# Two-layer hybrid mixer with retention, Fourier and pooling branches and adaptive normalization

A Trainium2 kernel in Tile, and a series of changes to it. Each change is traced through the code, then its result is given.

The kernel runs two layers over 512 tokens, keeping matrix precision by splitting F32 operands into F32R high and low parts that `mm3` multiplies in three matmuls. `stream` walks the weight blocks two k-tiles at a time: raw loads four chunks ahead, splits two chunks ahead, products into `acc` tiles of a five-slot PSUM pool. Smaller steps (retention heads, Fourier maps, pooling windows) are queued in `mix` and traced between products, with the three-slot `mx` PSUM tag; adaptive-norm products other than layer 0's shift and scale run on VectorE through the `bg` queue. Most intermediates share tag `g` of pool `gp` with 40 slots. Tile inserts all semaphores, and `manual_schedule` holds the PE to the order of the code.

## The inputs

The reference program's inputs, by name, type and shape:

~~~text
x: float32 [1, 256, 2048]
c: float32 [1, 2048]
ctx: float32 [1, 256, 2048]
c_ctx: float32 [2048]
w_ada: float32 [2, 2048, 6144]
b_ada: float32 [2, 6144]
norm_g: float32 [2, 2048]
w_in: float32 [2, 2048, 12288]
w_fourier: float32 [2, 4, 128, 128]
w_pool: float32 [2, 4, 128, 128]
pool_scale: float32 [2, 512]
ret_decay_logit: float32 [2, 2, 8]
w_up_fourier: float32 [2, 512, 2048]
w_up_pool: float32 [2, 512, 2048]
w_up_ret: float32 [2, 1024, 2048]
w_out: float32 [2, 2048, 2048]
final_norm_g: float32 [2048]
~~~

## The kernel

This version passes the check below. Parts that the changes do not touch are left out, as marked.

~~~python
import math
from collections import deque
from contextlib import ExitStack
import numpy as np
import concourse.bass as bass
import concourse.tile as tile
from concourse import mybir
from concourse._compat import with_exitstack
F32 = mybir.dt.float32
F32R = mybir.dt.float32r
BF16 = mybir.dt.bfloat16
AF = mybir.ActivationFunctionType
ALU = mybir.AluOpType
AX = mybir.AxisListType
PSUM = bass.MemoryType.PSUM
P = 128
D = 2048
KT = D // P
DEPTH = 2
NTOK = 512
SEQ = 256
HEADS = 8
DK = 128
EPS = 1e-6
QSCALE = DK ** -0.5
C_FX, C_FG, C_PX, C_PG = 0, 512, 1024, 1536
C_Q, C_K, C_V, C_RG, C_MG = 2048, 3072, 4096, 5120, 6144
V_BADA = 0
V_G = V_BADA + DEPTH * 48
V_PS = V_G + DEPTH * KT
V_C = V_PS + DEPTH * 4
V_LG = V_C + KT * 2
V_N = V_LG + DEPTH * 16
@with_exitstack
def hybrid_kernel(ctx: ExitStack, tc: tile.TileContext, a: dict, out: bass.AP):
    nc = tc.nc
    V, S, T, G = nc.vector, nc.scalar, nc.tensor, nc.gpsimd
    n_name = [0]
    def nm(s):
        n_name[0] += 1
        return f"{s}_{n_name[0]}"
    const = ctx.enter_context(tc.tile_pool(name="const", bufs=1))
    st = ctx.enter_context(tc.tile_pool(name="st", bufs=1))
    hm = ctx.enter_context(tc.tile_pool(name="hm", bufs=2 * KT))
    sm = ctx.enter_context(tc.tile_pool(name="sm", bufs=8))
    accp = ctx.enter_context(tc.tile_pool(name="accp", bufs=5, space=PSUM))
    mxp = ctx.enter_context(tc.tile_pool(name="mxp", bufs=3, space=PSUM))
    def acc():
        return accp.tile([P, 512], F32, tag="acc", name=nm("acc"))
    def mx():
        return mxp.tile([P, 512], F32, tag="mx", name=nm("mx"))
    def gen(dtype=F32):
        return gp.tile([P, 512], dtype, tag="g", name=nm("g"))
    def hmt(dtype=F32R):
        return hm.tile([P, 512], dtype, tag="hm", name=nm("hm"))
    ident = const.tile([P, P], F32, name="ident")
    vec = const.tile([P, V_N], F32, name="vec")
    nc.sync.dma_start(out=vec, in_=a["vecs"])
    nc.gpsimd.dma_start(out=ident, in_=a["c_ident"])
    cw = const.tile([P, 4], F32, name="cw")
    nc.gpsimd.dma_start(out=cw, in_=a["c_w"])
    ones = const.tile([P, P], F32, name="ones")
    V.memset(ones, 1.0)
    ones_r = const.tile([P, P], F32R, name="ones_r")
    S.activation(ones_r, ones, AF.Copy)
    epst = const.tile([P, 1], F32, name="epst")
    V.memset(epst, EPS)
    sc = const.tile([P, KT, 2], F32, name="sc")
    S.activation(sc.rearrange("p k s -> p (k s)"), vec[:, V_C:V_C + 2 * KT], AF.Silu)
    b1 = const.tile([P, DEPTH, KT], F32, name="b1")
# ... lines 71 to 73 left out
    lg = const.tile([P, DEPTH, 2, 8], F32, name="lg")
    wst = const.tile([P, DEPTH, 2, 2, 8], F32, name="wst")
    def decay_constants():
        nlg = DEPTH * 16
        lgx = vec[:, V_LG:V_LG + nlg]
        lgf = lg.rearrange("p l d h -> p (l d h)")
        def tiny(name):
            return sm.tile([P, nlg], F32, tag="tiny", name=nm(name))
        t_abs, t_e, t_d, t_s, t_s2, t_p = (tiny("t") for _ in range(6))
        V.tensor_scalar(t_abs, lgx, -1.0, None, op0=ALU.mult)
        V.tensor_tensor(t_abs, t_abs, lgx, op=ALU.max)
        yield
        S.activation(t_e, t_abs, AF.Exp, scale=-1.0)
        yield
        V.tensor_scalar(t_d, t_e, 2.0, None, op0=ALU.add)
        V.reciprocal(t_d, t_d)
        yield
        V.tensor_tensor(t_s, t_e, t_d, op=ALU.mult)
        yield
        V.tensor_tensor(t_s2, t_s, t_s, op=ALU.mult)
        yield
        V.tensor_scalar(t_p, t_s2, 2.0 / 17.0, 2.0 / 15.0, op0=ALU.mult, op1=ALU.add)
        for c in (13, 11, 9, 7, 5, 3, 1):
            V.tensor_tensor(t_p, t_p, t_s2, op=ALU.mult)
            yield
            V.tensor_scalar(t_p, t_p, 2.0 / c, None, op0=ALU.add)
            yield
        V.tensor_tensor(t_p, t_p, t_s, op=ALU.mult)
        yield
        V.tensor_scalar(lgf, lgx, 0.0, None, op0=ALU.min)
        V.tensor_tensor(lgf, lgf, t_p, op=ALU.subtract)
        yield
        for l in range(DEPTH):
            for t in range(2):
                for d in range(2):
                    V.tensor_scalar(wst[:, l, t, d, :], lg[:, l, d, :], cw[:, 2 * t + d:2 * t + d + 1], None, op0=ALU.mult)
        wstf = wst.rearrange("p l t d h -> p (l t d h)")
        S.activation(wstf, wstf, AF.Exp)
        yield
        V.tensor_scalar(wstf, wstf, QSCALE, None, op0=ALU.mult)
    gs = [const.tile([P, KT, 2], F32, name=f"gs{l}") for l in range(DEPTH)]
    sh = [const.tile([P, KT, 2], F32, name=f"sh{l}") for l in range(DEPTH)]
    def mm3(ps, A, B, first, last):
        (ah, al), (bh, bl) = A, B
        T.matmul(ps, ah, bh, start=first, stop=False)
        T.matmul(ps, ah, bl, start=False, stop=False)
        T.matmul(ps, al, bh, start=False, stop=last)
    def wview(name, l, c0, width):
        return a[name][l].rearrange("(k p) c -> p k c", p=P)[:, :, c0:c0 + width]
    bg = deque()
    class Steps:
        def __init__(self):
            self.q, self.now, self.free, self.pace = deque(), 0.0, 0.0, 1.0
        def append(self, fn, gap=2.0, after=5.0):
            self.q.append((fn, gap, self.now + after))
        def passed(self, us):
            self.now += us
            while self.q and self.now >= max(self.free, self.q[0][2]):
                fn, gap, ready = self.q.popleft()
                self.free = max(self.free, ready) + gap * self.pace
                fn()
        def flush(self):
            while self.q:
                self.q.popleft()[0]()
    mix = Steps()
    class Block:
        def __init__(self, wsrc, nkt, width, units, act, done, before=None, keep=None):
            self.wsrc, self.nkt, self.width, self.units, self.act, self.done = wsrc, nkt, width, units, act, done
            self.before, self.keep = before, keep
            self.ps = None
        def load(self, k0):
            if self.keep and self.keep[k0] is not None:
                return None
            raw = st.tile([P, 2, 512], F32, tag="raw", bufs=4, name=nm("raw"))
            nc.sync.dma_start(out=raw[:, :, 0:self.width], in_=self.wsrc[:, k0:k0 + 2, :])
            return raw
        def split(self, k0, raw):
            if raw is None:
                return self.keep[k0]
            if self.keep is None:
                hi = st.tile([P, 2, 512], F32R, tag="whi", bufs=3, name=nm("whi"))
                lo = st.tile([P, 2, 512], F32R, tag="wlo", bufs=3, name=nm("wlo"))
                w = self.width
                S.activation(hi[:, :, 0:w], raw[:, :, 0:w], AF.Copy)
                V.tensor_tensor(lo[:, :, 0:w], raw[:, :, 0:w], hi[:, :, 0:w].bitcast(F32), op=ALU.subtract)
                return [(hi[:, kk, :], lo[:, kk, :]) for kk in range(2)]
            parts = []
            for kk in range(2):
                hi, lo = hmt(), gen(F32R)
                S.activation(hi, raw[:, kk, :], AF.Copy)
                V.tensor_tensor(lo, raw[:, kk, :], hi.bitcast(F32), op=ALU.subtract)
                parts.append((hi, lo))
            self.keep[k0] = parts
            return parts
        def products(self, k0, w):
            last = k0 + 2 == self.nkt
            if k0 == 0:
                if self.before:
                    self.before()
                self.ps = [None] * len(self.units)
            for u, (kind, c0, t0, n) in enumerate(self.units):
                if k0 == 0:
                    self.ps[u] = acc()
                ps = self.ps[u][:, 0:n]
                for kk in range(2):
                    kt = k0 + kk
                    wh, wl = w[kk]
                    if kind == "T":
                        mm3(ps, self.act(kt, t0, P), (wh[:, c0:c0 + n], wl[:, c0:c0 + n]), kt == 0, last and kk == 1)
                    else:
                        mm3(ps, (wh[:, c0:c0 + P], wl[:, c0:c0 + P]), self.act(kt, t0, n), kt == 0, last and kk == 1)
                if last:
                    self.done(u, self.ps[u])
                mix.passed(6 * n / 2400)
    def stream(blocks):
        chunks = [(b, k0) for b in blocks for k0 in range(0, b.nkt, 2)]
        n = len(chunks)
        raws, parts = {}, {}
        def ahead(i):
            if i < n:
                raws[i] = chunks[i][0].load(chunks[i][1])
        def prepare(i):
            if i < n:
                parts[i] = chunks[i][0].split(chunks[i][1], raws.pop(i))
        for i in range(4):
            ahead(i)
        for i in range(2):
            prepare(i)
        yield
        for i in range(n):
            prepare(i + 2)
            ahead(i + 4)
            chunks[i][0].products(chunks[i][1], parts.pop(i))
            if i % 8 in (1, 3, 5, 6, 7) and bg:
                bg.popleft()()
    h = [None] * KT
    with tc.tile_pool(name="start", bufs=1) as sp:
        sc32 = sp.tile([P, KT, 32], F32, tag="sc32", name="sc32")
        V.memset(sc32, 0.0)
        V.tensor_copy(sc32[:, :, 0:2], sc)
        wada = a["w_ada"][0].rearrange("(k p) c -> p k c", p=P)
        NF = 3
        width = 512 + NF * P
        wa, w0, wsp = {}, {}, []
        def load_ada(kb):
            for i in range(2):
                for q in range(2):
                    n = 2 * kb + (i if q else 0)
                    tag, bufs = (("raw", 4) if n % 3 < 2 else ("bgraw", 2)) if i == q else (("whi", 3) if i else ("wlo", 3))
                    w = st.tile([P, 2, 512], F32, tag=tag, bufs=bufs, name=nm("wa")).rearrange("p a (b c) -> p (a b) c", c=P)
                    nc.sync.dma_start(out=w, in_=wada[:, 8 * q:8 * q + 8, i * D + kb * P:i * D + (kb + 1) * P])
                    wa[kb, i, q] = w
        def load_first(kb):
            raw = sp.tile([P, 2, width], F32, tag="w0", bufs=2, name=nm("w0"))
            nc.sync.dma_start(out=raw[:, :, 0:512], in_=wview("w_in", 0, C_V, 512)[:, kb:kb + 2, :])
            nc.sync.dma_start(out=raw[:, :, 512:], in_=wview("w_in", 0, C_RG, NF * P)[:, kb:kb + 2, :])
            w0[kb], w0[kb + 1] = raw[:, 0, :], raw[:, 1, :]
        def first_products(kb, units):
            (whi, wlo), (hh, hl) = wsp[kb], h[kb]
            first, last = kb == 0, kb == KT - 1
            for u in units:
                if u < 4:
                    ts_ = slice(u * P, (u + 1) * P)
                    mm3(v0_acc[u], (hh[:, ts_], hl[:, ts_]), (whi[:, 0:512], wlo[:, 0:512]), first, last)
                else:
                    cs_ = slice(512 + (u - 4) * P, 512 + (u - 3) * P)
                    mm3(rg_acc[u - 4], (whi[:, cs_], wlo[:, cs_]), h[kb], first, last)
        def ada(kb):
            both = mx()
            ps = both[:, 0:2 * P]
            for i in range(2):
                for kt in range(KT):
                    g4 = kt % 4
                    T.matmul(ps[32 * g4:32 * g4 + 32, i * P:(i + 1) * P], sc32[:, kt, :], wa[kb, i, kt // 8][:, kt % 8, :],
                             start=kt < 4, stop=kt >= KT - 4, tile_position=(0, 32 * g4))
            asb = sp.tile([P, 2 * P], F32, tag="asb", bufs=2, name=nm("asb"))
            V.tensor_copy(asb, ps)
            return both[:, 2 * P:], asb
        decays = decay_constants()
        xn = []
        for t in range(4):
            src = a["ctx"] if t < 2 else a["x"]
            xt = [hmt(F32) for _ in range(4)]
            for j in range(4):
                nc.sync.dma_start(out=xt[j], in_=src[0, (t % 2) * P:(t % 2 + 1) * P, 512 * j:512 * j + 512])
            xn.append(xt)
        load_ada(0)
        load_first(0)
        load_ada(1)
        xnT = sp.tile([P, KT, 512], F32, tag="xnT", name="xnT")
        def normalize(t):
            ss = sm.tile([P, 4], F32, tag="sst", name=nm("ss"))
            for j in range(4):
                junk = sp.tile([P, 512], BF16, tag="junk", bufs=2, name=nm("junk"))
                S.activation(junk, xn[t][j], AF.Square, accum_out=ss[:, j:j + 1])
            rs = sm.tile([P, 1], F32, tag="rs", name=nm("rs"))
            V.tensor_reduce(rs, ss, axis=AX.X, op=ALU.add)
            S.activation(rs, rs, AF.Sqrt, scale=1.0 / D, bias=epst)
            V.reciprocal(rs, rs)
            for j in range(4):
                V.tensor_scalar(xn[t][j], xn[t][j], rs, None, op0=ALU.mult)
        def transposed_in(t):
            for q4 in range(4):
                pt = mx() if q4 % 2 else acc()
                for i in range(4):
                    T.transpose(pt[:, i * P:(i + 1) * P], xn[t][q4][:, i * P:(i + 1) * P], ident)
                eng = V.tensor_copy if q4 == 1 else S.copy
                eng(xnT[:, 4 * q4:4 * q4 + 4, t * P:(t + 1) * P], pt.rearrange("p (k c) -> p k c", k=4))
        for t in range(5):
            if t < 4:
                normalize(t)
            if t:
                transposed_in(t - 1)
        started = ada(0)
        v0_acc = [acc() for _ in range(4)]
        rg_acc = [acc(), mx(), mx()]
        for kb in range(KT):
            if kb % 2 == 0 and kb + 2 < KT:
                load_first(kb + 2)
            if kb + 2 < KT:
                load_ada(kb + 2)
            pst, asb = started if kb == 0 else ada(kb)
            if kb:
                first_products(kb - 1, range(2))
            for i in range(2):
                T.transpose(pst[:, i * P:(i + 1) * P], asb[:, i * P:(i + 1) * P], ident)
            red = sm.tile([P, 2, 2], F32, tag="red", name=nm("red"))
            V.tensor_reduce(red, pst.rearrange("p (i g r) -> p i r g", i=2, g=4)[:, :, 0:2, :], axis=AX.X, op=ALU.add)
            V.tensor_scalar(sh[0][:, kb, :], red[:, 0, :], vec[:, V_BADA + kb:V_BADA + kb + 1], None, op0=ALU.add)
            V.tensor_scalar(gs[0][:, kb, :], red[:, 1, :], b1[:, 0, kb:kb + 1], vec[:, V_G + kb:V_G + kb + 1], op0=ALU.add, op1=ALU.mult)
            h32 = sp.tile([P, 512], F32, tag="h32", bufs=2, name=nm("h32"))
            for s in range(2):
                V.tensor_scalar(h32[:, s * SEQ:(s + 1) * SEQ], xnT[:, kb, s * SEQ:(s + 1) * SEQ],
                                gs[0][:, kb, s:s + 1], sh[0][:, kb, s:s + 1], op0=ALU.mult, op1=ALU.add)
            hh, hl = hmt(), hmt()
            S.activation(hh, h32, AF.Copy)
            V.tensor_tensor(hl, h32, hh.bitcast(F32), op=ALU.subtract)
            h[kb] = (hh, hl)
            whi = sp.tile([P, width], F32R, tag="w0h", bufs=3, name=nm("w0h"))
            wlo = sp.tile([P, width], F32R, tag="w0l", bufs=3, name=nm("w0l"))
            S.activation(whi, w0[kb], AF.Copy)
            V.tensor_tensor(wlo, w0[kb], whi.bitcast(F32), op=ALU.subtract)
            wsp.append((whi, wlo))
            if kb:
                first_products(kb - 1, range(2, 4 + NF))
            for _ in range(2):
                next(decays, None)
        first_products(KT - 1, range(4 + NF))
        for _ in decays:
            pass
    gp = ctx.enter_context(tc.tile_pool(name="gp", bufs=40))
    g = gen
    def split(src, n=512, new=gen):
        if n <= 256:
            both = new(F32R)
            hh, hl = both[:, 0:256], both[:, 256:]
        else:
            hh, hl = new(F32R), new(F32R)
        S.activation(hh[:, 0:n], src[:, 0:n], AF.Copy)
        V.tensor_tensor(hl[:, 0:n], src[:, 0:n], hh[:, 0:n].bitcast(F32), op=ALU.subtract)
        return hh, hl
    gates = {}
    def bg_chunk(l, cols, vecs, finish):
        accs, raws = {}, {}
        todo = [(ci, c0, k0) for ci, c0 in enumerate(cols) for k0 in range(0, KT, 2)]
        def load(i):
            if i < len(todo):
                _, c0, k0 = todo[i]
                raws[i] = st.tile([P, 2, 512], F32, tag="bgraw", bufs=2, name=nm("bgraw"))
                nc.gpsimd.dma_start(out=raws[i], in_=wview("w_ada", l, c0, 512)[:, k0:k0 + 2, :])
        def unit(i):
            ci, _, k0 = todo[i]
            def run():
                if i == 0:
                    load(0)
                load(i + 1)
                raw = raws.pop(i)
                for kk in range(2):
                    for v in vecs:
                        s = sc[:, k0 + kk, v:v + 1]
                        if k0 + kk == 0:
                            accs[ci, v] = st.tile([P, 512], F32, tag="bga", bufs=4, name=nm("bga"))
                            V.tensor_scalar(accs[ci, v], raw[:, kk, :], s, None, op0=ALU.mult)
                        else:
                            V.scalar_tensor_tensor(accs[ci, v], raw[:, kk, :], s, accs[ci, v], op0=ALU.mult, op1=ALU.add)
            return run
        bg.extend(unit(i) for i in range(len(todo)))
        bg.append(lambda: None)
        bg.append(lambda: mix.append(lambda: finish(accs)))
    def bg_gate(l, j, vecs):
        c0 = 2 * D + 512 * j
        def finish(accs):
            bt = g()
            nc.gpsimd.dma_start(out=bt, in_=a["b_ada"][l, c0:c0 + 512].partition_broadcast(P))
            parts = {v: split(accs[0, v]) for v in vecs}
            def total(v):
                ps = mx()
                for i, part in enumerate(parts[v]):
                    T.matmul(ps, ones_r, part, start=i == 0, stop=i == 1)
                gt = g()
                V.tensor_tensor(gt, ps, bt, op=ALU.add)
                gates[l, v, j] = gt
            for v in vecs:
                mix.append(lambda v=v: total(v))
        bg_chunk(l, [c0], vecs, finish)
    def bg_mod(l, j):
        def finish(accs):
            ps = mx()
            for i in range(2):
                for v in range(2):
                    q = 2 * i + v
                    T.matmul(ps[32 * q:32 * q + 32, :], ones[:, 0:32], accs[i, v], start=True, stop=True, tile_position=(0, 32 * q))
            sb = g()
            S.copy(sb, ps)
            def spread():
                pt = mx()
                for i in range(4):
                    T.transpose(pt[:, i * P:(i + 1) * P], sb[:, i * P:(i + 1) * P], ident)
                vw = pt.rearrange("p (k i v r) -> p k i v r", k=4, i=2, v=2)
                ks = slice(4 * j, 4 * j + 4)
                o = V_BADA + 48 * l + 4 * j
                V.tensor_tensor(sh[l][:, ks, :], vw[:, :, 0, :, 0], vec[:, o:o + 4].unsqueeze(2).to_broadcast([P, 4, 2]), op=ALU.add)
                V.tensor_tensor(gs[l][:, ks, :], vw[:, :, 1, :, 0], b1[:, l, ks].unsqueeze(2).to_broadcast([P, 4, 2]), op=ALU.add)
                og = V_G + KT * l + 4 * j
                V.tensor_tensor(gs[l][:, ks, :], gs[l][:, ks, :], vec[:, og:og + 4].unsqueeze(2).to_broadcast([P, 4, 2]), op=ALU.mult)
            mix.append(spread)
        bg_chunk(l, [512 * j, D + 512 * j], (0, 1), finish)
    xres, h1 = {}, {}
    def layer(l):
        last = l == DEPTH - 1
        tok0, ntok = (0, NTOK) if not last else (SEQ, SEQ)
        seqs = (0, 1) if not last else (1,)
        tiles = (0, 1, 2, 3) if not last else (2, 3)
        blocks = []
        def hact(kt, t0, n):
            if l == 0:
                return tuple(x[:, t0:t0 + n] for x in h[kt])
            s, o = divmod(t0, SEQ)
            return tuple(x[:, o:o + n] for x in h1[kt, s])
        def flat(tiles_):
            return lambda kt, t0, n: tuple(x[:, t0:t0 + n] for x in tiles_[kt])
        def tblock(c0, tls, done):
            blocks.append(Block(wview("w_in", l, c0, 512), KT, 512, [("T", 0, t * P, 512) for t in tls], hact, lambda u, ps: done(tls[u], ps)))
        def fblock(c0, n, done):
            blocks.append(Block(wview("w_in", l, c0, n * P), KT, n * P, [("F", i * P, tok0, ntok) for i in range(n)], hact, done))
        def start_at_block(fn):
            i = len(blocks)
            def attach():
                old = blocks[i].before
                blocks[i].before = (lambda: (old(), fn())) if old else fn
            later.append(attach)
        later = []
        def blocks_pace(i):
            later.append(lambda: setattr(blocks[i], "before", lambda: setattr(mix, "pace", 0.65)))
        def silu(ps):
            o = g()
            S.activation(o[:, 0:ntok], ps[:, 0:ntok], AF.Silu)
            return o
        def evac(ps):
            o = g()
            S.copy(o, ps)
            return o
        cst = {}
        def retention_constants():
            for n in ("rope", "dpos", "dneg", "dcr"):
                cst[n] = g()
                nc.gpsimd.dma_start(out=cst[n], in_=a["c_" + n])
        rope_r = {}
        def rope_a(src, t):
            rope4 = cst["rope"].rearrange("p (t k c) -> p t k c", t=2, k=2)
            o, r2 = src[t], g()
            pv = o.rearrange("p (h f x c) -> p h f x c", h=4, f=2, x=2)
            rv = r2.rearrange("p (h f x c) -> p h f x c", h=4, f=2, x=2)
            sv = rope4[:, t - 2, 1, :].rearrange("p (f x c) -> p f x c", f=2, x=2)
            for x in range(2):
                G.tensor_tensor(rv[:, :, :, x, :], pv[:, :, :, 1 - x, :], sv[:, :, x, :].unsqueeze(1).to_broadcast([P, 4, 2, 32]), op=ALU.mult)
            rope_r[t] = r2
        def rope_b(src, t):
            rope4 = cst["rope"].rearrange("p (t k c) -> p t k c", t=2, k=2)
            o = src[t]
            ov = o.rearrange("p (h c) -> p h c", h=4)
            V.tensor_tensor(ov, ov, rope4[:, t - 2, 0, :].unsqueeze(1).to_broadcast([P, 4, P]), op=ALU.mult)
            V.tensor_tensor(o, o, rope_r.pop(t), op=ALU.add)
        silu_r, o_r, y_r = {}, {}, {}
        def gated(hd):
            if hd in silu_r and hd in o_r:
                yt, sr = o_r.pop(hd), silu_r.pop(hd)
                def product():
                    V.tensor_tensor(yt[:, 0:ntok], yt[:, 0:ntok], sr[:, 0:ntok], op=ALU.mult)
                def parts():
                    y_r[hd] = split(yt, ntok)
                mix.append(product, gap=0.8, after=0)
                mix.append(parts, gap=0.8, after=0)
        class Half:
            def __init__(self, half):
                self.half = half
                self.v, self.k, self.q = {}, {}, {}
                self.kT, self.qT, self.st, self.dec, self.at = {}, {}, {}, {}, {}
                self.osb, self.sq = {}, {}
            def v_done(self, t, ps):
                self.v[t] = evac(ps)
# ... lines 475 to 516 left out
            def heads_T(self, src, tls, dst, hd):
                n = len(tls) * P
                pt = mx()
                for i, t in enumerate(tls):
                    T.transpose(pt[:, i * P:(i + 1) * P], src[t][:, hd * P:(hd + 1) * P], ident)
                dst[hd] = g()
                S.copy(dst[hd][:, 0:n], pt[:, 0:n])
            def decayed(self, d):
                self.kd = []
                for t in range(2):
                    o = g()
                    V.tensor_tensor(o.rearrange("p (h c) -> p h c", h=4), self.k[t].rearrange("p (h c) -> p h c", h=4),
                                    wst[:, l, t, d, 4 * self.half:4 * self.half + 4].unsqueeze(2).to_broadcast([P, 4, P]), op=ALU.mult)
                    self.kd.append(o)
            def state(self, d):
                ps = mx()
                for hh in range(4):
                    c = slice(hh * P, (hh + 1) * P)
                    for t in range(2):
                        T.matmul(ps[:, c], self.kd[t][:, c], self.v[t][:, c], start=t == 0, stop=t == 1)
                self.st[d] = evac(ps)
            def decays_a(self, hh):
                hd = 4 * self.half + hh
                lf, lb = lg[:, l, 0, hd:hd + 1], lg[:, l, 1, hd:hd + 1]
                E, qd = g(), g()
                V.tensor_scalar(E, cst["dpos"], lf, None, op0=ALU.mult)
                V.scalar_tensor_tensor(E, cst["dneg"], lb, E, op0=ALU.mult, op1=ALU.add)
                S.activation(qd[:, 0:SEQ], cst["dcr"][:, 0:SEQ], AF.Exp, scale=lf)
                S.activation(qd[:, SEQ:], cst["dcr"][:, SEQ:], AF.Exp, scale=lb)
                S.activation(E, E, AF.Exp)
                self.dec[hh] = E, qd
            def decays_b(self, hh):
                E, qd = self.dec[hh]
                for jt in range(2):
                    dd = E[:, jt * 384:jt * 384 + P]
                    G.tensor_tensor(dd, dd, ident, op=ALU.add)
                q0 = SEQ - tok0
                qv = self.qT[hh][:, q0:q0 + SEQ]
                qd3 = qd.rearrange("p (d i) -> p d i", d=2)
                G.tensor_tensor(qd3, qd3, qv.unsqueeze(1).to_broadcast([P, 2, SEQ]), op=ALU.mult)
            def scores(self, hh):
                E = self.dec[hh][0]
                for s in seqs:
                    ps = mx()
                    qs = self.qT[hh][:, s * SEQ - tok0:s * SEQ - tok0 + SEQ]
                    for jt in range(2):
                        k0 = s * SEQ + jt * P
                        T.matmul(ps[:, jt * SEQ:(jt + 1) * SEQ], self.kT[hh][:, k0:k0 + P], qs, start=True, stop=True)
                    self.at[hh, s] = g()
                    V.scalar_tensor_tensor(self.at[hh, s], ps, QSCALE, E, op0=ALU.mult, op1=ALU.mult)
            def attend(self, hh):
                c = slice(hh * P, (hh + 1) * P)
                qd = self.dec.pop(hh)[1]
                po = mx()
                for s in seqs:
                    o = po[:, s * SEQ - tok0:s * SEQ - tok0 + SEQ]
                    at = self.at.pop((hh, s))
                    for jt in range(2):
                        T.matmul(o, self.v[2 * s + jt][:, c], at[:, jt * SEQ:(jt + 1) * SEQ], start=jt == 0, stop=jt == 1 and s == 0)
                    if s == 1:
                        for d in range(2):
# ... lines 578 to 581 left out
            def squares(self, hh):
                osb, o2 = self.osb[hh]
                G.tensor_tensor(o2[:, 0:ntok], osb[:, 0:ntok], osb[:, 0:ntok], op=ALU.mult)
                self.sq[hh] = split(o2, ntok)
            def norm_a(self, hh):
                o2 = self.osb[hh][1]
                pm = mx()
                for i, part in enumerate(self.sq.pop(hh)):
                    T.matmul(pm[:, 0:ntok], ones_r, part[:, 0:ntok], start=i == 0, stop=i == 1)
                S.activation(o2[:, 0:ntok], pm[:, 0:ntok], AF.Sqrt, scale=1.0 / DK, bias=epst)
            def norm_b(self, hh):
                osb, o2 = self.osb.pop(hh)
                V.reciprocal(o2[:, 0:ntok], o2[:, 0:ntok])
                V.tensor_tensor(osb[:, 0:ntok], osb[:, 0:ntok], o2[:, 0:ntok], op=ALU.mult)
                hd = 4 * self.half + hh
                o_r[hd] = osb
                gated(hd)
        def rg_done(hd, ps):
            silu_r[hd] = silu(ps)
            gated(hd)
        halves = [Half(0), Half(1)]
        start_at_block(retention_constants)
        if last:
            blocks_pace(len(blocks) + 2)
        for i, hf in enumerate(halves):
            if last:
                tblock(C_Q + 512 * i, tiles, hf.q_done)
                tblock(C_V + 512 * i, (0, 1, 2, 3), hf.v_done)
                tblock(C_K + 512 * i, (0, 1, 2, 3), hf.k_done)
            else:
                if i:
                    tblock(C_V + 512 * i, (0, 1, 2, 3), hf.v_done)
                tblock(C_K + 512 * i, (0, 1, 2, 3), hf.k_done)
                tblock(C_Q + 512 * i, tiles, hf.q_done)
        hd = 0 if last else len(rg_acc)
        while hd < HEADS:
            n = min(4, HEADS - hd)
# ... lines 619 to 621 left out
        def branch(b, wname, nkt, y, first):
            gt = {}
            for j in range(4):
                def gate_done(i, ps, j=j):
                    o = g()
                    S.activation(o[:, 0:ntok], ps[:, 0:ntok], AF.Sigmoid)
                    gt[j, i] = o
                def up_done(i, ps, j=j):
                    o, d = gt.pop((j, i)), 4 * j + i
                    V.tensor_tensor(o[:, 0:ntok], ps[:, 0:ntok], o[:, 0:ntok], op=ALU.mult)
                    if first:
                        merged[d] = o
                    else:
                        G.tensor_tensor(merged[d][:, 0:ntok], merged[d][:, 0:ntok], o[:, 0:ntok], op=ALU.add)
                if j == 1 and b == (2 if last else 0):
                    start_at_block(lambda: [bg_gate(l, jj, seqs) for jj in range(4)])
                fblock(C_MG + b * D + 512 * j, 4, gate_done)
                blocks.append(Block(wview(wname, l, 512 * j, 512), nkt, 512, [("F", i * P, 0, ntok) for i in range(4)],
                                    lambda kt, t0, n: tuple(x[:, t0:t0 + n] for x in y[kt]), up_done, before=mix.flush if j == 0 else None))
        branch(2, "w_up_ret", 8, y_r, True)
        ufx, silu_f, y_f = {}, {}, {}
        ft = {}
        def fourier_constants():
            for n in ("wf", "ccsc", "cs"):
                ft[n] = g()
            nc.gpsimd.dma_start(out=ft["wf"].rearrange("p (g c) -> p g c", g=4), in_=a["w_fourier"][l].rearrange("g p c -> p g c"))
            nc.gpsimd.dma_start(out=ft["ccsc"][:, 0:2 * P], in_=a["c_ccsc"])
            nc.gpsimd.dma_start(out=ft["cs"].rearrange("p (t c) -> p t c", t=2), in_=a["c_cs"].rearrange("t p c -> p t c"))
        def fx_done(t, ps):
            ufx[t] = evac(ps)
        def channel_maps():
            wf, ccsc = ft.pop("wf"), ft.pop("ccsc")
            for i in range(2):
                ps = mx()
                T.matmul(ps, ccsc[:, i * P:(i + 1) * P], wf, start=True, stop=True)
                ft["c", i] = evac(ps)
        def positions(gi):
            ps = mx()
            for s in seqs:
                o = ps[:, s * SEQ - tok0:s * SEQ - tok0 + SEQ]
                for jt in range(2):
                    T.matmul(o, ufx[2 * s + jt][:, gi * P:(gi + 1) * P], ft["cs"][:, jt * SEQ:(jt + 1) * SEQ], start=jt == 0, stop=jt == 1)
            ft["z", gi] = g()
            S.copy(ft["z", gi][:, 0:ntok], ps[:, 0:ntok])
# ... lines 666 to 678 left out
        def mirrored(gi):
            y, y3, b3 = ft.pop(("y", gi))
            V.tensor_tensor(y3[:, :, P + 1:], y3[:, :, P - 1:0:-1], b3[:, :, ::-1], op=ALU.subtract)
            V.tensor_tensor(y3[:, :, 1:P], y3[:, :, 1:P], b3, op=ALU.add)
            yt = silu_f.pop(gi)
            V.tensor_tensor(yt[:, 0:ntok], y[:, 0:ntok], yt[:, 0:ntok], op=ALU.mult)
            y_f[gi] = split(yt, ntok)
        def fg_done(i, ps):
            silu_f[i] = silu(ps)
            if i == 3:
                for n in range(6):
                    if n < 4:
                        mix.append(lambda n=n: positions(n))
                    if 1 <= n < 5:
                        mix.append(lambda n=n: channels(n - 1))
                    if n > 1:
                        mix.append(lambda n=n: mirrored(n - 2), gap=1.0)
        start_at_block(fourier_constants)
        tblock(C_FX, tiles, fx_done)
        start_at_block(lambda: mix.append(channel_maps))
        fblock(C_FG, 4, fg_done)
        branch(0, "w_up_fourier", 4, y_f, False)
        upx, silu_p, y_p = {}, {}, {}
        pc = {}
        def pool_constants():
            pc["w"] = g()
            nc.gpsimd.dma_start(out=pc["w"].rearrange("p (g c) -> p g c", g=4), in_=a["w_pool"][l].rearrange("g p c -> p g c"))
        def pool_matrix(gi):
            if gi < 4:
                raw, pc[gi] = g(), g(F32R)
                nc.gpsimd.dma_start(out=raw, in_=a["c_pool"][gi])
                S.activation(pc[gi], raw, AF.Copy)
                pc["n", gi] = g()
                for s in seqs:
                    nc.gpsimd.dma_start(out=pc["n", gi][:, s * SEQ - tok0:s * SEQ - tok0 + SEQ], in_=a["c_cnt"][gi].partition_broadcast(P))
        def px_done(t, ps):
            hi, lo = g(F32R), g(F32R)
            S.activation(hi, ps, AF.Copy)
            V.tensor_tensor(lo, ps, hi.bitcast(F32), op=ALU.subtract)
            upx[t] = hi, lo
        def windows(gi):
            pool_matrix(gi + 1)
            pmat, cnt = pc.pop(gi), pc.pop(("n", gi))
            ps = mx()
            for s in seqs:
                o = ps[:, s * SEQ - tok0:s * SEQ - tok0 + SEQ]
                for jt in range(2):
                    for i, part in enumerate(upx[2 * s + jt]):
                        T.matmul(o, part[:, gi * P:(gi + 1) * P], pmat[:, jt * SEQ:(jt + 1) * SEQ], start=jt + i == 0, stop=jt + i == 2)
            V.tensor_tensor(cnt[:, 0:ntok], ps[:, 0:ntok], cnt[:, 0:ntok], op=ALU.mult)
            pc["p", gi] = cnt
        def pooled(gi):
            po = mx()
            T.matmul(po[:, 0:ntok], pc["w"][:, gi * P:(gi + 1) * P], pc.pop(("p", gi))[:, 0:ntok], start=True, stop=True)
            yt = silu_p.pop(gi)
            o = V_PS + 4 * l + gi
            V.scalar_tensor_tensor(yt[:, 0:ntok], po[:, 0:ntok], vec[:, o:o + 1], yt[:, 0:ntok], op0=ALU.mult, op1=ALU.mult)
            y_p[gi] = split(yt, ntok)
        def pg_done(i, ps):
            silu_p[i] = silu(ps)
            if i == 3:
                for n in range(5):
                    if n < 4:
                        mix.append(lambda n=n: windows(n))
                    if n:
                        mix.append(lambda n=n: pooled(n - 1))
        tblock(C_PX, tiles, px_done)
        start_at_block(lambda: (pool_constants(), pool_matrix(0)))
        fblock(C_PG, 4, pg_done)
        branch(1, "w_up_pool", 4, y_p, False)
        m, sst, rs = {}, {}, {}
        def split_merged(d):
            m[d] = split(merged.pop(d), ntok, hmt)
        def out_start():
            while bg:
                bg.popleft()()
            mix.flush()
            for d in range(KT):
                split_merged(d)
        def projected(j, t, ps):
            if l == 0:
                xin = xins.pop((j, t))
            else:
                xin = xres[t, j]
            xo = g()
            V.tensor_tensor(xo, ps, gates[l, t // 2, j], op=ALU.mult)
            V.tensor_tensor(xo, xo, xin, op=ALU.add)
            if j == 0:
                sst[t] = sm.tile([P, 4], F32, tag="sst", name=nm("sst"))
            junk = g()
            S.activation(junk, xo, AF.Square, accum_out=sst[t][:, j:j + 1])
            if j == 3:
                r = sm.tile([P, 1], F32, tag="rs", name=nm("rs"))
# ... lines 772 to 775 left out
            return xo
        def project(j, tls, done, before=None, keep=None):
            blocks.append(Block(wview("w_out", l, 512 * j, 512), KT, 512, [("T", 0, t * P - tok0, 512) for t in tls],
                                flat(m), lambda u, ps: done(j, tls[u], ps), before, keep))
        if last:
            xg, fgs = {}, {}
            def final_gains():
                for j in range(4):
                    fgs[j] = g()
                    nc.gpsimd.dma_start(out=fgs[j], in_=a["final_norm_g"][512 * j:512 * j + 512].partition_broadcast(P))
# ... lines 786 to 802 left out
        else:
            xins, xn_, xT = {}, {}, {}
            def transposed(j, s, c2):
                o = g()
                pt = mx()
                for c in range(2):
                    for t in range(2):
                        cc = 2 * c2 + c
                        T.transpose(pt[:, (2 * c + t) * P:(2 * c + t + 1) * P], xn_[2 * s + t, j][:, cc * P:(cc + 1) * P], ident)
                S.copy(o, pt)
                xT[s, 2 * j + c2] = o
            def row_scale(s):
                ps = mx()
                for t in range(2):
                    rb = g()[:, 0:P]
                    V.tensor_scalar(rb, ones, rs[2 * s + t], None, op0=ALU.mult)
                    T.matmul(ps[:, t * P:(t + 1) * P], rb, ident, start=True, stop=True)
                xT[s] = g()
                S.copy(xT[s][:, 0:SEQ], ps[:, 0:SEQ])
                xts[s, 0] = scaled(s, 0)
            def scaled(s, kt):
                xt = xT[s, kt // 2][:, (kt % 2) * SEQ:(kt % 2 + 1) * SEQ]
                G.tensor_tensor(xt, xt, xT[s][:, 0:SEQ], op=ALU.mult)
                return xt
            def next_h(s, kt):
                if kt + 1 < KT:
                    xts[s, kt + 1] = scaled(s, kt + 1)
                xt = xts.pop((s, kt))
                S.activation(xt, xt, AF.Identity, scale=gs[1][:, kt, s:s + 1], bias=sh[1][:, kt, s:s + 1])
                h1[kt, s] = split(xt, SEQ, hmt)
            xts = {}
            def load_x(j, tls):
                for t in tls:
                    xins[j, t] = g()
                    src = a["ctx"] if t < 2 else a["x"]
                    nc.gpsimd.dma_start(out=xins[j, t], in_=src[0, (t % 2) * P:(t % 2 + 1) * P, 512 * j:512 * j + 512])
# ... lines 839 to 914 left out
_DIRECT = ["x", "ctx", "w_ada", "b_ada", "w_in", "w_fourier", "w_pool", "w_up_fourier", "w_up_pool", "w_up_ret", "w_out", "final_norm_g"]
def kernel(**inputs):
# ... lines 917 to 919 left out
    def cols(v):
        return [np.ascontiguousarray(r.reshape(-1, P).T) for r in v]
    vecs = np.concatenate(
        cols(i["b_ada"]) + cols(i["norm_g"]) + cols(i["pool_scale"])
        + [np.stack([i["c_ctx"].reshape(KT, P).T, i["c"][0].reshape(KT, P).T], axis=2).reshape(P, 2 * KT)]
        + [np.broadcast_to(i["ret_decay_logit"].reshape(1, -1), (P, DEPTH * 16))],
        axis=1,
# ... lines 927 to 929 left out
    arrays.update(_constants())
    nc = _bacc.Bacc("TRN2", target_bir_lowering=False, num_devices=1)
    feed, aps = {}, {}
    for name, v in arrays.items():
        feed[f"in_{name}_dram"] = v
        aps[name] = nc.dram_tensor(f"in_{name}_dram", v.shape, mybir.dt.from_np(v.dtype), kind="ExternalInput").ap()
    o = nc.dram_tensor("out_0_dram", (1, SEQ, D), F32, kind="ExternalOutput").ap()
    with tile.TileContext(nc) as tc:
        with tc.manual_schedule(engines={mybir.EngineType.PE}):
            hybrid_kernel(tc, aps, o)
    r = _run(nc, [feed], core_ids=[0])
    return r.results[0]["out_0_dram"]
~~~

## The check

Each version is built for the chip and then run in the instruction-level simulator with its race detector on. The run must end, and the outputs must be finite and agree with the reference within bounds. A version can fail by a data race (a PSUM bank conflict among them), a semaphore race, a deadlock, NaN or inf, wrong values, a read of memory that it has not written, or a refusal by the build. The simulator fills memory that was never written with NaN and refuses most reads of bytes that still belong to an earlier tile. Tile gives a tile its slot at its first write; tiles of one tag take their slots in the order in which the code first writes them, while other ready work may be reordered; a deadlock over slots is found when the kernel is built.

## Change 1, to the kernel above

~~~diff
--- before.py
+++ after.py
@@ -130,7 +130,7 @@
             self.now += us
             while self.q and self.now >= max(self.free, self.q[0][2]):
                 fn, gap, ready = self.q.popleft()
-                self.free = max(self.free, ready) + gap * self.pace
+                self.free = max(self.free, ready) + gap
                 fn()
         def flush(self):
             while self.q:
@@ -250,6 +250,7 @@
             V.tensor_copy(asb, ps)
             return both[:, 2 * P:], asb
         decays = decay_constants()
+        load_ada(0)
         xn = []
         for t in range(4):
             src = a["ctx"] if t < 2 else a["x"]
@@ -257,7 +258,6 @@
             for j in range(4):
                 nc.sync.dma_start(out=xt[j], in_=src[0, (t % 2) * P:(t % 2 + 1) * P, 512 * j:512 * j + 512])
             xn.append(xt)
-        load_ada(0)
         load_first(0)
         load_ada(1)
         xnT = sp.tile([P, KT, 512], F32, tag="xnT", name="xnT")
@@ -279,12 +279,12 @@
                     T.transpose(pt[:, i * P:(i + 1) * P], xn[t][q4][:, i * P:(i + 1) * P], ident)
                 eng = V.tensor_copy if q4 == 1 else S.copy
                 eng(xnT[:, 4 * q4:4 * q4 + 4, t * P:(t + 1) * P], pt.rearrange("p (k c) -> p k c", k=4))
+        started = ada(0)
         for t in range(5):
             if t < 4:
                 normalize(t)
             if t:
                 transposed_in(t - 1)
-        started = ada(0)
         v0_acc = [acc() for _ in range(4)]
         rg_acc = [acc(), mx(), mx()]
         for kb in range(KT):
@@ -321,7 +321,7 @@
         first_products(KT - 1, range(4 + NF))
         for _ in decays:
             pass
-    gp = ctx.enter_context(tc.tile_pool(name="gp", bufs=40))
+    gp = ctx.enter_context(tc.tile_pool(name="gp", bufs=34))
     g = gen
     def split(src, n=512, new=gen):
         if n <= 256:
@@ -935,7 +935,7 @@
         aps[name] = nc.dram_tensor(f"in_{name}_dram", v.shape, mybir.dt.from_np(v.dtype), kind="ExternalInput").ap()
     o = nc.dram_tensor("out_0_dram", (1, SEQ, D), F32, kind="ExternalOutput").ap()
     with tile.TileContext(nc) as tc:
-        with tc.manual_schedule(engines={mybir.EngineType.PE}):
+        with tc.manual_schedule(engines={mybir.EngineType.PE, }):
             hybrid_kernel(tc, aps, o)
     r = _run(nc, [feed], core_ids=[0])
     return r.results[0]["out_0_dram"]
~~~

The change moves `load_ada(0)` ahead of the token loads and `ada(0)` ahead of the transposes, drops `pace` from the step spacing and cuts `gp` from 40 to 34 buffers. Two things are to be checked: whether the `mx` tile held by `started` leaves `transposed_in` and `rg_acc` the slots they need, and whether 34 slots of tag `g` cover every tile alive at once.

`mxp` has three slots. `started = ada(0)` keeps one until the reduction at `kb == 0` reads `pst`. `transposed_in` takes `mx()` only for odd `q4`, and one copy frees each, so two slots rotate. `rg_acc` is first written at `kb == 1`: two tiles plus that of `ada(1)` make three. This place holds.

At the end of layer 0's `C_PG` block, tag `g` needs 16 `merged`, eight `upx`, `pc["w"]`, `pc[0]`, `pc["n", 0]`, four `silu_p` and four `gates` (ten `bg` pops make a pair): 35 for 34 slots. `silu_p[3]` waits and keeps one `acc`; the next block's four fill the five, so the PE reaches `windows(0)`. Its matmuls release `pc[0]`, and `silu_p[3]` takes that slot.

Now `raw` of `pool_matrix(1)` finds 34 held. `merged` and `gates` live until the output stage, `upx` until `windows(3)`, `pc["w"]` until `pooled(3)`. `pc["p", 0]` and `silu_p[0]` need `pooled(0)`, whose matmul follows `windows(1)` on the PE. `windows(1)` reads `pc[1]`, copied from `raw`. The circle is closed.

Verdict: it deadlocks.

Result: the version deadlocked.

~~~text
DeadlockException: Deadlock detected!
Tile bgraw_2315_14277 (needed by I-14278, InstDMACopy from kernel.py::343) is waiting for a slot of tag 'bgraw' of pool 'st' (bufs=2); all of that tag's slots are held by bgraw_2309_14240, bgraw_2310_14242.
Tile bga_2311_14244 (needed by I-14245, InstTensorScalarPtr from kernel.py::356) is waiting for a slot of tag 'bga' of pool 'st' (bufs=4); all of that tag's slots are held by bga_1280_8051, bga_1281_8053, bga_1394_8726, bga_1395_8728.
[cut]
~~~

## Change 2, to the kernel above

~~~diff
--- before.py
+++ after.py
@@ -113,11 +113,12 @@
         V.tensor_scalar(wstf, wstf, QSCALE, None, op0=ALU.mult)
     gs = [const.tile([P, KT, 2], F32, name=f"gs{l}") for l in range(DEPTH)]
     sh = [const.tile([P, KT, 2], F32, name=f"sh{l}") for l in range(DEPTH)]
+    at = {}
     def mm3(ps, A, B, first, last):
         (ah, al), (bh, bl) = A, B
         T.matmul(ps, ah, bh, start=first, stop=False)
         T.matmul(ps, ah, bl, start=False, stop=False)
-        T.matmul(ps, al, bh, start=False, stop=last)
+        at["product"] = T.matmul(ps, al, bh, start=False, stop=last)
     def wview(name, l, c0, width):
         return a[name][l].rearrange("(k p) c -> p k c", p=P)[:, :, c0:c0 + width]
     bg = deque()
@@ -204,7 +205,7 @@
             prepare(i + 2)
             ahead(i + 4)
             chunks[i][0].products(chunks[i][1], parts.pop(i))
-            if i % 8 in (1, 3, 5, 6, 7) and bg:
+            if i > 5 and i % 8 in (1, 3, 5, 6, 7) and bg:
                 bg.popleft()()
     h = [None] * KT
     with tc.tile_pool(name="start", bufs=1) as sp:
@@ -216,13 +217,13 @@
         width = 512 + NF * P
         wa, w0, wsp = {}, {}, []
         def load_ada(kb):
-            for i in range(2):
-                for q in range(2):
-                    n = 2 * kb + (i if q else 0)
-                    tag, bufs = (("raw", 4) if n % 3 < 2 else ("bgraw", 2)) if i == q else (("whi", 3) if i else ("wlo", 3))
-                    w = st.tile([P, 2, 512], F32, tag=tag, bufs=bufs, name=nm("wa")).rearrange("p a (b c) -> p (a b) c", c=P)
-                    nc.sync.dma_start(out=w, in_=wada[:, 8 * q:8 * q + 8, i * D + kb * P:i * D + (kb + 1) * P])
-                    wa[kb, i, q] = w
+            for q in range(4):
+                n = 2 * kb + (q == 3)
+                tag, bufs = (("raw", 4) if n % 3 < 2 else ("bgraw", 2)) if q in (0, 3) else (("whi", 3), ("wlo", 3))[q - 1]
+                w = st.tile([P, 2, 512], F32, tag=tag, bufs=bufs, name=nm("wa")).rearrange("p a (k i c) -> p (a k) i c", i=2, c=P)
+                for i in range(2):
+                    nc.sync.dma_start(out=w[:, :, i, :], in_=wada[:, 4 * q:4 * q + 4, i * D + kb * P:i * D + (kb + 1) * P])
+                wa[kb, q] = w
         def load_first(kb):
             raw = sp.tile([P, 2, width], F32, tag="w0", bufs=2, name=nm("w0"))
             nc.sync.dma_start(out=raw[:, :, 0:512], in_=wview("w_in", 0, C_V, 512)[:, kb:kb + 2, :])
@@ -241,11 +242,10 @@
         def ada(kb):
             both = mx()
             ps = both[:, 0:2 * P]
-            for i in range(2):
-                for kt in range(KT):
-                    g4 = kt % 4
-                    T.matmul(ps[32 * g4:32 * g4 + 32, i * P:(i + 1) * P], sc32[:, kt, :], wa[kb, i, kt // 8][:, kt % 8, :],
-                             start=kt < 4, stop=kt >= KT - 4, tile_position=(0, 32 * g4))
+            for kt in range(KT):
+                g4 = kt % 4
+                T.matmul(ps[32 * g4:32 * g4 + 32, :], sc32[:, kt, :], wa[kb, kt // 4][:, kt % 4, :, :].rearrange("p i c -> p (i c)"),
+                         start=kt < 4, stop=kt >= KT - 4, tile_position=(0, 32 * g4))
             asb = sp.tile([P, 2 * P], F32, tag="asb", bufs=2, name=nm("asb"))
             V.tensor_copy(asb, ps)
             return both[:, 2 * P:], asb
@@ -340,7 +340,11 @@
             if i < len(todo):
                 _, c0, k0 = todo[i]
                 raws[i] = st.tile([P, 2, 512], F32, tag="bgraw", bufs=2, name=nm("bgraw"))
-                nc.gpsimd.dma_start(out=raws[i], in_=wview("w_ada", l, c0, 512)[:, k0:k0 + 2, :])
+                dma = nc.sync.dma_start(out=raws[i], in_=wview("w_ada", l, c0, 512)[:, k0:k0 + 2, :])
+                if "background" not in at:
+                    at["background"] = dma
+                    tc.add_manual_dep(dma.ins, at["product"].ins.name, mybir.DependencyInfo(mybir.DependencyClass.Sync, mybir.DependencyReason.DATA),
+                                      reason="not before the first products")
         def unit(i):
             ci, _, k0 = todo[i]
             def run():
@@ -699,15 +703,14 @@
         fblock(C_FG, 4, fg_done)
         branch(0, "w_up_fourier", 4, y_f, False)
         upx, silu_p, y_p = {}, {}, {}
-        pc = {}
+        pc, ahead_ = {}, 3 if last else 1
         def pool_constants():
             pc["w"] = g()
             nc.gpsimd.dma_start(out=pc["w"].rearrange("p (g c) -> p g c", g=4), in_=a["w_pool"][l].rearrange("g p c -> p g c"))
         def pool_matrix(gi):
             if gi < 4:
-                raw, pc[gi] = g(), g(F32R)
-                nc.gpsimd.dma_start(out=raw, in_=a["c_pool"][gi])
-                S.activation(pc[gi], raw, AF.Copy)
+                pc[gi] = g(F32R)
+                nc.gpsimd.dma_start(out=pc[gi], in_=a["c_pool"][gi].bitcast(F32R))
                 pc["n", gi] = g()
                 for s in seqs:
                     nc.gpsimd.dma_start(out=pc["n", gi][:, s * SEQ - tok0:s * SEQ - tok0 + SEQ], in_=a["c_cnt"][gi].partition_broadcast(P))
@@ -717,7 +720,7 @@
             V.tensor_tensor(lo, ps, hi.bitcast(F32), op=ALU.subtract)
             upx[t] = hi, lo
         def windows(gi):
-            pool_matrix(gi + 1)
+            pool_matrix(gi + ahead_)
             pmat, cnt = pc.pop(gi), pc.pop(("n", gi))
             ps = mx()
             for s in seqs:
@@ -743,7 +746,7 @@
                     if n:
                         mix.append(lambda n=n: pooled(n - 1))
         tblock(C_PX, tiles, px_done)
-        start_at_block(lambda: (pool_constants(), pool_matrix(0)))
+        start_at_block(lambda: (pool_constants(), [pool_matrix(gi) for gi in range(ahead_)]))
         fblock(C_PG, 4, pg_done)
         branch(1, "w_up_pool", 4, y_p, False)
         m, sst, rs = {}, {}, {}
~~~

The change regroups the `load_ada` tiles, moves background loads to the sync queue, the first behind a manual dependency, loads `c_pool` straight into F32R tiles and prefetches `ahead_` pool matrices. Two things are to be checked: whether the wait on `at["product"]` and on `bgraw` slots never blocks loads that its own release needs, and whether the `gp` slots suffice with `ahead_` matrices held.

`at["product"]` is a matmul traced before the first background load, and the loads it needs were traced earlier still. A `bgraw` slot is freed by the VectorE reads of the preceding unit. Only the PE is held to code order, so `raw` loads on the sync queue need not stand behind a `bgraw` load that lacks a slot. This place holds.

In the last layer `ahead_` is 3, so the `C_PG` block starts with `pc["w"]` and three pairs of `pc[gi]` and `pc["n", gi]`: seven tiles. Also alive are eight `xres` (two token tiles, four column groups), 16 `merged`, four `gates` and four `upx`. That is 39, and `silu_p[0]` takes slot 40.

`silu_p[1]` must wait, so the accumulators of units 1, 2 and 3 stay: three of five `acc` slots. The next block's units 0 and 1 take the other two, and its unit 2 stops the PE. A pass adds 0.64, so `windows(0)`, due after 5.0, stands behind unit 2. Only the window steps can release the first `g` tile, and they wait for `acc`, which waits for `silu_p[1]`.

Verdict: it deadlocks.

Result: the version deadlocked.

~~~text
DeadlockException: Deadlock detected!
Tile g_2820_17478 (needed by I-17479, InstActivation from kernel.py::434) is waiting for a slot of tag 'g' of pool 'gp' (bufs=40); all of that tag's slots are held by g_1633_10096, g_1636_10108, g_1683_10398, g_1685_10409, g_1731_10698, g_1733_10709, g_1771_10886, g_1774_10901, g_2275_13822, g_2276_13830, g_2277_13838, g_2278_13846, g_2329_14221, g_2330_14229, g_2331_14237, g_2332_14245, g_2387_14632, g_2388_14640, g_2389_14648, g_2390_14656, g_2392_14661, g_2442_15039, g_2443_15047, g_2444_15055, g_2445_15063, g_2470_15213, g_2551_15673, g_2649_16286, g_2780_17216, g_2781_17217, g_2782_17226, [cut]
[cut]
~~~

## Change 3, to the kernel above

~~~diff
--- before.py
+++ after.py
@@ -123,14 +123,14 @@
     bg = deque()
     class Steps:
         def __init__(self):
-            self.q, self.now, self.free, self.pace = deque(), 0.0, 0.0, 1.0
+            self.q, self.now, self.free = deque(), 0.0, 0.0
         def append(self, fn, gap=2.0, after=5.0):
             self.q.append((fn, gap, self.now + after))
         def passed(self, us):
             self.now += us
             while self.q and self.now >= max(self.free, self.q[0][2]):
                 fn, gap, ready = self.q.popleft()
-                self.free = max(self.free, ready) + gap * self.pace
+                self.free = max(self.free, ready) + gap
                 fn()
         def flush(self):
             while self.q:
@@ -250,6 +250,7 @@
             V.tensor_copy(asb, ps)
             return both[:, 2 * P:], asb
         decays = decay_constants()
+        load_ada(0)
         xn = []
         for t in range(4):
             src = a["ctx"] if t < 2 else a["x"]
@@ -257,7 +258,6 @@
             for j in range(4):
                 nc.sync.dma_start(out=xt[j], in_=src[0, (t % 2) * P:(t % 2 + 1) * P, 512 * j:512 * j + 512])
             xn.append(xt)
-        load_ada(0)
         load_first(0)
         load_ada(1)
         xnT = sp.tile([P, KT, 512], F32, tag="xnT", name="xnT")
@@ -279,12 +279,12 @@
                     T.transpose(pt[:, i * P:(i + 1) * P], xn[t][q4][:, i * P:(i + 1) * P], ident)
                 eng = V.tensor_copy if q4 == 1 else S.copy
                 eng(xnT[:, 4 * q4:4 * q4 + 4, t * P:(t + 1) * P], pt.rearrange("p (k c) -> p k c", k=4))
+        started = ada(0)
         for t in range(5):
             if t < 4:
                 normalize(t)
             if t:
                 transposed_in(t - 1)
-        started = ada(0)
         v0_acc = [acc() for _ in range(4)]
         rg_acc = [acc(), mx(), mx()]
         for kb in range(KT):
@@ -321,7 +321,7 @@
         first_products(KT - 1, range(4 + NF))
         for _ in decays:
             pass
-    gp = ctx.enter_context(tc.tile_pool(name="gp", bufs=40))
+    gp = ctx.enter_context(tc.tile_pool(name="gp", bufs=32))
     g = gen
     def split(src, n=512, new=gen):
         if n <= 256:
@@ -384,7 +384,7 @@
                     q = 2 * i + v
                     T.matmul(ps[32 * q:32 * q + 32, :], ones[:, 0:32], accs[i, v], start=True, stop=True, tile_position=(0, 32 * q))
             sb = g()
-            S.copy(sb, ps)
+            V.tensor_copy(sb, ps)
             def spread():
                 pt = mx()
                 for i in range(4):
@@ -423,8 +423,6 @@
                 blocks[i].before = (lambda: (old(), fn())) if old else fn
             later.append(attach)
         later = []
-        def blocks_pace(i):
-            later.append(lambda: setattr(blocks[i], "before", lambda: setattr(mix, "pace", 0.65)))
         def silu(ps):
             o = g()
             S.activation(o[:, 0:ntok], ps[:, 0:ntok], AF.Silu)
@@ -549,11 +547,11 @@
                 E, qd = self.dec[hh]
                 for jt in range(2):
                     dd = E[:, jt * 384:jt * 384 + P]
-                    G.tensor_tensor(dd, dd, ident, op=ALU.add)
+                    V.tensor_tensor(dd, dd, ident, op=ALU.add)
                 q0 = SEQ - tok0
                 qv = self.qT[hh][:, q0:q0 + SEQ]
                 qd3 = qd.rearrange("p (d i) -> p d i", d=2)
-                G.tensor_tensor(qd3, qd3, qv.unsqueeze(1).to_broadcast([P, 2, SEQ]), op=ALU.mult)
+                V.tensor_tensor(qd3, qd3, qv.unsqueeze(1).to_broadcast([P, 2, SEQ]), op=ALU.mult)
             def scores(self, hh):
                 E = self.dec[hh][0]
                 for s in seqs:
@@ -601,8 +599,6 @@
             gated(hd)
         halves = [Half(0), Half(1)]
         start_at_block(retention_constants)
-        if last:
-            blocks_pace(len(blocks) + 2)
         for i, hf in enumerate(halves):
             if last:
                 tblock(C_Q + 512 * i, tiles, hf.q_done)
@@ -633,7 +629,7 @@
                         merged[d] = o
                     else:
                         G.tensor_tensor(merged[d][:, 0:ntok], merged[d][:, 0:ntok], o[:, 0:ntok], op=ALU.add)
-                if j == 1 and b == (2 if last else 0):
+                if b == 0 and j == 1:
                     start_at_block(lambda: [bg_gate(l, jj, seqs) for jj in range(4)])
                 fblock(C_MG + b * D + 512 * j, 4, gate_done)
                 blocks.append(Block(wview(wname, l, 512 * j, 512), nkt, 512, [("F", i * P, 0, ntok) for i in range(4)],
@@ -935,7 +931,7 @@
         aps[name] = nc.dram_tensor(f"in_{name}_dram", v.shape, mybir.dt.from_np(v.dtype), kind="ExternalInput").ap()
     o = nc.dram_tensor("out_0_dram", (1, SEQ, D), F32, kind="ExternalOutput").ap()
     with tile.TileContext(nc) as tc:
-        with tc.manual_schedule(engines={mybir.EngineType.PE}):
+        with tc.manual_schedule():
             hybrid_kernel(tc, aps, o)
     r = _run(nc, [feed], core_ids=[0])
     return r.results[0]["out_0_dram"]
~~~

The change calls `manual_schedule()` without an engine list, cuts `gp` to 32 buffers, removes pacing, starts `ada(0)` earlier, moves some GpSimd and Scalar work to Vector and delays the last layer's `bg_gate`. Two things are to be checked: whether the resulting instruction order never puts an engine's wait ahead of work it depends on, and whether 32 slots cover all live `g` tiles.

`load_ada(0)` and the write of `sc32` precede `ada(0)`, and `decays_a` writes `E` and `qd` before the moved VectorE lines read them. Code order therefore puts each of these writers before its reader. It also fixes where `windows(0)` stands on the PE: `mix.append` sets `after=5.0` in `C_PG` unit 3, and each `mix.passed` adds 6 * 512 / 2400 = 1.28. Four passes are needed, so its matmuls come after unit 2 of the next block.

In layer 0, tag `g` then holds 16 `merged`, four `gates` from two finished `bg_gate` pairs, eight `upx`, `pc["w"]`, `pc[0]` and `pc["n", 0]`: 31. `silu_p[0]` is the 32nd, and `silu_p[1]` has no slot.

The accumulators of units 1, 2 and 3 therefore stay in three of five `acc` slots. Units 0 and 1 of the next block take two, and unit 2 waits, stopping the PE. The first release, of `pc[0]`, needs `windows(0)` behind unit 2. Unit 2 needs an `acc` slot, which needs `silu_p[1]`, which needs that release: a deadlock.

Verdict: it deadlocks.

Result: the version deadlocked.

~~~text
DeadlockException: Deadlock detected!
Tile g_1343_8481 (needed by I-8482, InstActivation from kernel.py::428) is waiting for a slot of tag 'g' of pool 'gp' (bufs=32); all of that tag's slots are held by g_1190_7455, g_1201_7490, g_1277_8045, g_1286_8078, g_1298_8176, g_1299_8177, g_1300_8186, g_1301_8187, g_1302_8196, g_1303_8197, g_1304_8206, g_1305_8207, g_1310_8222, g_1312_8225, g_1313_8228, g_1342_8473, g_755_4380, g_756_4388, g_757_4396, g_758_4404, g_812_4804, g_813_4812, g_814_4820, g_815_4828, g_865_5218, g_866_5226, g_867_5234, g_868_5242, g_926_5659, g_927_5667, g_928_5675, g_929_5683.
Tile raw_1373_8625 (needed by I-8626, InstDMACopy from kernel.py::148) is waiting for a slot of tag 'raw' of pool 'st' (bufs=4); all of that tag's slots are held by raw_1338_8431, raw_1341_8465, raw_1348_8503, raw_1359_8554.
[cut]
~~~

## Change 4, to the kernel above

~~~diff
--- before.py
+++ after.py
@@ -204,7 +204,7 @@
             prepare(i + 2)
             ahead(i + 4)
             chunks[i][0].products(chunks[i][1], parts.pop(i))
-            if i % 8 in (1, 3, 5, 6, 7) and bg:
+            if i > 5 and i % 8 in (1, 3, 5, 6, 7) and bg:
                 bg.popleft()()
     h = [None] * KT
     with tc.tile_pool(name="start", bufs=1) as sp:
@@ -216,13 +216,13 @@
         width = 512 + NF * P
         wa, w0, wsp = {}, {}, []
         def load_ada(kb):
-            for i in range(2):
-                for q in range(2):
-                    n = 2 * kb + (i if q else 0)
-                    tag, bufs = (("raw", 4) if n % 3 < 2 else ("bgraw", 2)) if i == q else (("whi", 3) if i else ("wlo", 3))
-                    w = st.tile([P, 2, 512], F32, tag=tag, bufs=bufs, name=nm("wa")).rearrange("p a (b c) -> p (a b) c", c=P)
-                    nc.sync.dma_start(out=w, in_=wada[:, 8 * q:8 * q + 8, i * D + kb * P:i * D + (kb + 1) * P])
-                    wa[kb, i, q] = w
+            for q in range(4):
+                n = 2 * kb + (q == 3)
+                tag, bufs = (("raw", 4) if n % 3 < 2 else ("bgraw", 2)) if q in (0, 3) else (("whi", 3), ("wlo", 3))[q - 1]
+                w = st.tile([P, 2, 512], F32, tag=tag, bufs=bufs, name=nm("wa")).rearrange("p a (k i c) -> p (a k) i c", i=2, c=P)
+                for i in range(2):
+                    nc.sync.dma_start(out=w[:, :, i, :], in_=wada[:, 4 * q:4 * q + 4, i * D + kb * P:i * D + (kb + 1) * P])
+                wa[kb, q] = w
         def load_first(kb):
             raw = sp.tile([P, 2, width], F32, tag="w0", bufs=2, name=nm("w0"))
             nc.sync.dma_start(out=raw[:, :, 0:512], in_=wview("w_in", 0, C_V, 512)[:, kb:kb + 2, :])
@@ -241,11 +241,10 @@
         def ada(kb):
             both = mx()
             ps = both[:, 0:2 * P]
-            for i in range(2):
-                for kt in range(KT):
-                    g4 = kt % 4
-                    T.matmul(ps[32 * g4:32 * g4 + 32, i * P:(i + 1) * P], sc32[:, kt, :], wa[kb, i, kt // 8][:, kt % 8, :],
-                             start=kt < 4, stop=kt >= KT - 4, tile_position=(0, 32 * g4))
+            for kt in range(KT):
+                g4 = kt % 4
+                T.matmul(ps[32 * g4:32 * g4 + 32, :], sc32[:, kt, :], wa[kb, kt // 4][:, kt % 4, :, :].rearrange("p i c -> p (i c)"),
+                         start=kt < 4, stop=kt >= KT - 4, tile_position=(0, 32 * g4))
             asb = sp.tile([P, 2 * P], F32, tag="asb", bufs=2, name=nm("asb"))
             V.tensor_copy(asb, ps)
             return both[:, 2 * P:], asb
@@ -705,9 +704,8 @@
             nc.gpsimd.dma_start(out=pc["w"].rearrange("p (g c) -> p g c", g=4), in_=a["w_pool"][l].rearrange("g p c -> p g c"))
         def pool_matrix(gi):
             if gi < 4:
-                raw, pc[gi] = g(), g(F32R)
-                nc.gpsimd.dma_start(out=raw, in_=a["c_pool"][gi])
-                S.activation(pc[gi], raw, AF.Copy)
+                pc[gi] = g(F32R)
+                nc.gpsimd.dma_start(out=pc[gi], in_=a["c_pool"][gi].bitcast(F32R))
                 pc["n", gi] = g()
                 for s in seqs:
                     nc.gpsimd.dma_start(out=pc["n", gi][:, s * SEQ - tok0:s * SEQ - tok0 + SEQ], in_=a["c_cnt"][gi].partition_broadcast(P))
@@ -743,7 +741,7 @@
                     if n:
                         mix.append(lambda n=n: pooled(n - 1))
         tblock(C_PX, tiles, px_done)
-        start_at_block(lambda: (pool_constants(), pool_matrix(0)))
+        start_at_block(lambda: (pool_constants(), pool_matrix(0), pool_matrix(1)))
         fblock(C_PG, 4, pg_done)
         branch(1, "w_up_pool", 4, y_p, False)
         m, sst, rs = {}, {}, {}
~~~

The change regroups the `load_ada` tiles so `ada` issues one matmul per `kt`, delays background units, loads `c_pool` straight into F32R tiles and calls `pool_matrix(1)` at block start. Two things are to be checked: whether each `wa[kb, q]` slice holds the columns `ada` multiplies, and whether `windows(0)` calling `pool_matrix(1)` again leaves correct `pc` entries and enough `gp` slots.

Each `wa[kb, q]` holds four k-tiles of two 128-column groups; the DMA for `i` fills `w[:, :, i, :]` from k-tiles `4 * q` to `4 * q + 3`. `ada` reads `wa[kb, kt // 4][:, kt % 4, :, :]`, so its 256 columns are shift then scale of k-tile `kt`. `start=kt < 4` falls once in each quadrant, the unit which the Trainium skill's page "PSUM — Partial Sum Buffer" says a first matmul clears.

`windows(0)` rebinds `pc[1]` and `pc["n", 1]` to new tiles with the same data. The earlier pair has only its DMAs as accessors, so its slots return. Entries 2 and 3 are filled before their pops.

The last layer needs eight `xres`, 16 `merged`, four `gates`, four `upx`, `pc["w"]`, `pc[0]`, `pc["n", 0]` and four `silu_p`: 39 of 40. `pc[1]` takes the last slot, and `pc["n", 1]` that of `pc[0]`. Then `windows(1)` frees `pc[1]` for `pc[2]`, and `pooled(0)` frees `pc["p", 0]` for `pc["n", 2]`. `windows(2)`, the split of `silu_p[0]` and `pooled(1)` serve the next three tiles. No releasing matmul reads the tile that waits.

Verdict: it passes the check.

Result: the version passed the check.

## Change 5, on top of change 4

~~~diff
--- before.py
+++ after.py
@@ -113,11 +113,12 @@
         V.tensor_scalar(wstf, wstf, QSCALE, None, op0=ALU.mult)
     gs = [const.tile([P, KT, 2], F32, name=f"gs{l}") for l in range(DEPTH)]
     sh = [const.tile([P, KT, 2], F32, name=f"sh{l}") for l in range(DEPTH)]
+    at = {}
     def mm3(ps, A, B, first, last):
         (ah, al), (bh, bl) = A, B
         T.matmul(ps, ah, bh, start=first, stop=False)
         T.matmul(ps, ah, bl, start=False, stop=False)
-        T.matmul(ps, al, bh, start=False, stop=last)
+        at["product"] = T.matmul(ps, al, bh, start=False, stop=last)
     def wview(name, l, c0, width):
         return a[name][l].rearrange("(k p) c -> p k c", p=P)[:, :, c0:c0 + width]
     bg = deque()
@@ -339,7 +340,11 @@
             if i < len(todo):
                 _, c0, k0 = todo[i]
                 raws[i] = st.tile([P, 2, 512], F32, tag="bgraw", bufs=2, name=nm("bgraw"))
-                nc.gpsimd.dma_start(out=raws[i], in_=wview("w_ada", l, c0, 512)[:, k0:k0 + 2, :])
+                dma = nc.sync.dma_start(out=raws[i], in_=wview("w_ada", l, c0, 512)[:, k0:k0 + 2, :])
+                if "background" not in at:
+                    at["background"] = dma
+                    tc.add_manual_dep(dma.ins, at["product"].ins.name, mybir.DependencyInfo(mybir.DependencyClass.Sync, mybir.DependencyReason.DATA),
+                                      reason="not before the first products")
         def unit(i):
             ci, _, k0 = todo[i]
             def run():
@@ -715,7 +720,7 @@
             V.tensor_tensor(lo, ps, hi.bitcast(F32), op=ALU.subtract)
             upx[t] = hi, lo
         def windows(gi):
-            pool_matrix(gi + 1)
+            pool_matrix(gi + 2)
             pmat, cnt = pc.pop(gi), pc.pop(("n", gi))
             ps = mx()
             for s in seqs:
~~~

The change moves background weight loads to the sync queue, makes the first wait on the latest `mm3` product through a manual dependency, and has `windows` fetch pool matrices two ahead. Two things are to be checked: whether `pool_matrix` fills every `pc` entry before `windows` pops it within the `gp` slots, and whether waits on `at["product"]` and `bgraw` never block loads needed for their release.

The block start fills entries 0 and 1, `windows(0)` fills 2, `windows(1)` fills 3, and `if gi < 4` stops the rest, so each entry is filled once before its pop. In layer 0, 16 `merged`, four `gates`, eight `upx`, `pc["w"]`, four pool tiles and four `silu_p` make 37; `windows(0)` goes to 39 and drops `pc[0]`, `windows(1)` goes to exactly 40.

The last layer needs eight `xres`, 16, four, four `upx`, one, four and four: 41. `silu_p[3]` waits with one `acc`, the next block's four fill the five, and the PE reaches `windows(0)`, which frees `pc[0]` for it. Then `windows(1)` frees `pc[1]` for `pc[2]`, `pooled(0)` serves `pc["n", 2]`, `windows(2)` serves `pc[3]`, `pooled(1)` serves `pc["n", 3]` and `windows(3)` serves the split of `silu_p[0]`. None of these matmuls reads the tile that waits.

`at["product"]` was traced before the load that waits for it, and its own loads earlier. A `bgraw` slot returns after the preceding unit's VectorE reads. Only the PE keeps code order, so ready `raw` loads may pass a `bgraw` load without a slot.

Verdict: it passes the check.

Result: the version passed the check.
